# A change to a kernel

A Trainium2 kernel in raw Bass. Each change is traced through the code before it is run; then its result is given, and at the end why.

## The inputs

From the reference program:

~~~python
D_MODEL = 1024
BATCH = 1
SEQ = 256
DEPTH = 2
N_MEM = 256
EPS = 1e-6
ROPE_THETA = 10000.0
ATT_HEADS = 8
ATT_KV_HEADS = 2
ATT_HEAD_DIM = D_MODEL // ATT_HEADS
IDX_HEADS = 4
IDX_DIM = 64
TOPK_MAX = 256
Q_BLOCK = 128
GDN_HEADS = 8
GDN_DK = 128
GDN_DV = 128
CONV_K = 4
CHUNK = 64
XATT_HEADS = 4
XATT_HEAD_DIM = D_MODEL // XATT_HEADS
FF_DIM = -(-8 * D_MODEL // (3 * 256)) * 256
A_Q = ATT_HEADS * ATT_HEAD_DIM
A_KV = ATT_KV_HEADS * ATT_HEAD_DIM
I_Q = IDX_HEADS * IDX_DIM
I_K = IDX_DIM
I_W = IDX_HEADS
B_QK = GDN_HEADS * GDN_DK
B_V = GDN_HEADS * GDN_DV
B_QKV = 2 * B_QK + B_V
B_A = GDN_HEADS
B_B = GDN_HEADS
G_A = A_Q
G_B = B_V
IN_SPLITS = (A_Q, A_KV, A_KV, I_Q, I_K, I_W, B_QKV, B_A, B_B, G_A, G_B)
IN_COLS = A_Q + 2 * A_KV + I_Q + I_K + I_W + B_QKV + B_A + B_B + G_A + G_B
kernel_name = "hybrid_dsa_gdn_parallel_block"
_drawn_inputs = setup_inputs
def setup_inputs(seed: int = 0) -> dict:
    key = jax.random.key(seed)
    ks = jax.random.split(key, 24)
    f32 = jnp.float32
    def dense(k, shape, fan_in):
        return jax.random.normal(k, shape, f32) * (fan_in ** -0.5)
    def gain(k):
        return 1.0 + 0.02 * jax.random.normal(k, (DEPTH, D_MODEL), f32)
    x = jax.random.normal(ks[0], (BATCH, SEQ, D_MODEL), f32)
    mem = jax.random.normal(ks[1], (BATCH, N_MEM, D_MODEL), f32)
    offsets = jax.random.randint(ks[2], (BATCH, 1), 0, 1024, dtype=jnp.int32)
    positions = offsets + jnp.arange(SEQ, dtype=jnp.int32)[None, :]
    dt = jnp.exp(jax.random.uniform(ks[6], (DEPTH, GDN_HEADS), f32,
                                    jnp.log(0.001), jnp.log(0.1)))
    return {
        "x": x,
        "mem": mem,
        "positions": positions,
        "norm_mix_pre": gain(ks[3]),
        "w_in": dense(ks[4], (DEPTH, D_MODEL, IN_COLS), D_MODEL),
        "conv_w": 0.5 * jax.random.normal(ks[5], (DEPTH, CONV_K, B_QKV), f32),
        "a_log": jnp.log(jax.random.uniform(ks[7], (DEPTH, GDN_HEADS), f32, 1.0, 16.0)),
        "dt_bias": dt + jnp.log(-jnp.expm1(-dt)),
        "gdn_norm": 1.0 + 0.02 * jax.random.normal(ks[8], (DEPTH, GDN_DV), f32),
        "w_out": dense(ks[9], (DEPTH, A_Q, D_MODEL), A_Q),
        "norm_mix_post": gain(ks[10]),
        "norm_x_pre": gain(ks[11]),
        "norm_mem": gain(ks[12]),
        "w_xq": dense(ks[13], (DEPTH, D_MODEL, D_MODEL), D_MODEL),
        "w_xkv": dense(ks[14], (DEPTH, D_MODEL, 2 * D_MODEL), D_MODEL),
        "w_xo": dense(ks[15], (DEPTH, D_MODEL, D_MODEL), D_MODEL),
        "norm_x_post": gain(ks[16]),
        "norm_ffn_pre": gain(ks[17]),
        "w_gu": dense(ks[18], (DEPTH, D_MODEL, 2 * FF_DIM), D_MODEL),
        "w_down": dense(ks[19], (DEPTH, FF_DIM, D_MODEL), FF_DIM),
        "norm_ffn_post": gain(ks[20]),
    }
def setup_inputs(seed=0):
    import zlib
    import numpy as np
    out = dict(_drawn_inputs(seed))
    spreads = {}
    factors = {'norm_x_pre': 3.009, 'norm_x_post': 2.948, 'norm_ffn_post': 3.622}
    for name, (base, spread) in spreads.items():
        noise = np.random.default_rng([zlib.crc32(name.encode()), seed]).standard_normal(out[name].shape)
        drawn = base * np.exp(spread * noise) if base else spread * noise
        out[name] = __import__('jax').numpy.asarray(drawn.astype(out[name].dtype))
    for name, factor in factors.items():
        out[name] = (out[name] * factor).astype(out[name].dtype)
    return out
~~~

## The kernel

This version passes the check below. Parts that the changes do not touch are left out, as marked.

~~~python
from contextlib import ExitStack
import numpy as np
import concourse.bass as bass
from concourse import mybir
ALU = mybir.AluOpType
ACT = mybir.ActivationFunctionType
AX_X = mybir.AxisListType.X
F32 = mybir.dt.float32
F32R = mybir.dt.float32r
BF16 = mybir.dt.bfloat16
I32 = mybir.dt.int32
P = 128
D = 1024
KT = D // P
S = 256
TILES = S // P
# ... lines 17 to 23 left out
G_HEADS = 8
# ... lines 25 to 30 left out
SIZES = dict(q=HEADS * DH, k=KV_HEADS * DH, v=KV_HEADS * DH, iq=IDX_HEADS * IDX_DIM, ik=IDX_DIM, iw=IDX_HEADS,
             bq=D, bk=D, bv=D, ba=G_HEADS, bb=G_HEADS, ga=D, gb=D)
# ... lines 33 to 54 left out
RAWS, HIGHS = 5, 4
# ... lines 56 to 83 left out
        self.after = {}
        self.layer = 0
class Steps:
    def __init__(self, plan, sem, name):
        self.plan, self.sem, self.name, self.count = plan, sem, name, 0
    def mark(self, what):
        self.count += 1
        self.plan.marks[self.name, self.plan.layer, what] = self.count
        return 1
    def at(self, layer, what):
        return self.sem, self.plan.marks.get((self.name, layer, what), 1)
def program(nc, plan, x_in, mem_in, pos_in, weights, params, pre_gains, post_gains, consts, consts_b, m_dram, t_dram, out):
    with ExitStack() as ctx:
        top = [SBUF_START]
        def sb(name, cols, dt=F32, at=None, skip=0):
# ... lines 99 to 124 left out
        gates_t = sb("gates", 2 * D * TILES)
# ... lines 126 to 141 left out
        after_t = sb("after", P, F32R)
        g_round_t = sb("g_round", 16, F32R)
        g_high_t, g_low_t = sb("g_high", 2048, F32R, vx_t), sb("g_low", 2048, F32R, attn_t)
        gain_t = sb("post_gain", D, F32, rc_t)
        y_high_t, y_low_t = sb("y_high", D * TILES, F32R, rb_t), sb("y_low", D * TILES, F32R, decay_t)
        ox_high_t, ox_low_t = sb("ox_high", D * TILES, F32R, attn_t), sb("ox_low", D * TILES, F32R, m_t)
        ff_t = sb("ff", 2 * 3 * 512, F32R, gates_t)
# ... lines 149 to 151 left out
        feat = lambda t: t[:, 0:D * TILES].rearrange("p (k t) -> p k t", t=S)
        mem_feat, kx, y = feat(mem_feat_t), feat(kx_t), feat(y_t)
        h = feat(h_both_t), feat(h_both_t[:, D * TILES:])
# ... lines 155 to 162 left out
        after = const_t[:, C_AFTER:C_AFTER + P]
# ... lines 164 to 170 left out
        gates = gates_t[:, :].rearrange("p (k t) -> p k t", t=S)
# ... lines 172 to 179 left out
        iq = rb_t[:, 0:512].rearrange("p (b t) -> p b t", b=2)
# ... lines 181 to 185 left out
        q = gates_t[:, 0:2048].rearrange("p (h t) -> p h t", h=HEADS)
        ff_tok = ra_t[:, 0:512]
        in_halves = lambda ap: ap.rearrange("p (b t) -> p b t", b=2)
        ff_sum = {"gate": in_halves(y_t[:, 0:512]), "up": in_halves(y_t[:, 512:1024])}
# ... lines 190 to 204 left out
        own = y_t[:, 1280:1792].rearrange("p (h n) -> p h n", h=4)
        v_new = grp(decay_t)
        k_dec = h_t[:, 0:1024].rearrange("p (h n) -> p h n", h=G_HEADS)
        state = h_t[:, 1024:2048].rearrange("p (h n) -> p h n", h=G_HEADS)
        o_tok = grp(m_t)
# ... lines 210 to 215 stand in the diff
        tiny_at = [0]
        def tiny(n):
            tiny_at[0] += n
            assert tiny_at[0] <= 480
            return tiny_t[:, tiny_at[0] - n:tiny_at[0]]
# ... lines 221 to 240 left out
        oss, oscale = two(), two()
# ... lines 242 to 251 left out
        slots = steps("slots")
# ... lines 253 to 262 left out
        act_gate = steps("act_gate")
# ... lines 264 to 272 left out
        dve_att = steps("dve_att")
        dve_gdn = steps("dve_gdn")
# ... lines 275 to 285 left out
        def bank(what):
            return psum[:, plan.banks.get((plan.layer, what), 0), :]
# ... lines 288 to 297 left out
        def cols(ap, n):
            m = ap.shape[-1]
            return ap.unsqueeze(2).broadcast_to([P, m, n])
# ... lines 301 to 318 left out
        def highs(act, done, upto):
            for n in range(done[0], min(upto, TOTAL)):
                act.wait_ge(raw_loaded[n % RAWS], 16 * (n // RAWS + 1))
                if n >= HIGHS:
                    act.wait_ge(slots.sem, n - HIGHS + 1)
# ... lines 324 to 349 left out
        def ahead(what, extra):
            return plan.after.get((plan.layer, what), 0) + extra
        block = ctx.enter_context(nc.Block())
        @block.sync
        def _(sp):
# ... lines 355 to 363 left out
            for n in range(RAWS, TOTAL):
                sp.wait_ge(slots.sem, n - RAWS + 1)
# ... lines 366 to 373 left out
        def _(pe):
# ... lines 375 to 384 left out
            for layer in range(DEPTH):
                plan.layer = layer
                last = {}
                turn = [0]
                used = [FIRST_AT[layer]]
                def mark(done, what):
                    plan.after[layer, what] = used[0]
                    return done.mark(what)
                def claim(what, reader, banks=range(7), turns=True):
                    b = min(banks, key=lambda b: ((b - turn[0]) % 8))
                    if turns:
                        turn[0] = (b + 1) % 8
                    if b in last:
                        pe.wait_ge(*last[b][0].at(layer, last[b][1]))
                    last[b] = reader
                    plan.banks[layer, what] = b
                    return psum[:, b, :]
# ... lines 402 to 419 left out
                def wide(key, act, reader, banks=range(7), waits={}):
                    o = claim(key, reader, banks)
                    for b in range(2):
                        mm = wide_half(o[:, b * S:(b + 1) * S], HALF_AT[(layer,) + key + (b,)], act, {} if b else waits)
                        mm.then_inc(slots.sem, mark(slots, key if b else (key, "first")))
                def wide_pair(part, i):
                    for b in range(2):
# ... lines 427 to 431 left out
                        mm.then_inc(slots.sem, mark(slots, (part, i) if b else ((part, i), "first")))
                def keys_half(i, b, at):
                    o = claim(("xk", i, b), (act_copy, ("xk", i, b)), (at,))
                    wide_half(o[:, 0:S], HALF_AT[layer, "xk", i, b], mem_gain).then_inc(slots.sem, mark(slots, ("xk", i, b)))
                def tall(part, i, act, outs, halves=range(2), waits={}):
                    for b in halves:
                        if b in waits:
                            pe.wait_ge(*waits[b])
                        w = weights_here(HALF_AT[layer, part, i, b])
                        for c in range(TILES):
                            for k2 in range(2):
                                k = 4 * (i % 2) + 2 * b + k2
                                mm = product(outs[c], pick(act, lambda t: t[:, k, c * P:(c + 1) * P]),
                                             pick(w, lambda t: t[:, k2 * 512:(k2 + 1) * 512]), k == 0, k == KT - 1)
                            if c == 0 and i == 3 and b == 1:
                                mm.then_inc(pe_out.sem, mark(pe_out, part))
                        mm.then_inc(slots.sem, mark(slots, (part, i) if b else ((part, i), "first")))
                def tall_end(part, i, act, outs):
                    w = []
                    for c in range(TILES):
                        for b in range(2):
# ... lines 453 to 458 left out
                            if c == 1:
                                mm.then_inc(slots.sem, mark(slots, (part, i) if b else ((part, i), "first")))
                        if c == 0:
                            mm.then_inc(pe_out.sem, mark(pe_out, part))
                def two_by_tile(part, act, outs):
                    w = []
                    for c in range(TILES):
                        for i in (2, 3):
                            for b in range(2):
# ... lines 468 to 473 left out
                                if c == 1:
                                    mm.then_inc(slots.sem, mark(slots, (part, i) if b else ((part, i), "first")))
# ... lines 476 to 509 left out
                wide(("iq", 0), h, (dve_rope, "iq"), (4,), waits={4: dve_part.at(layer, ("h_low", "mix", 1, 1))})
                o = claim(("small", 0), (dve_rope, "ik"), (5,))
                wide_half(o[:, 0:S], HALF_AT[layer, "small", 0, 0], h).then_inc(slots.sem, mark(slots, ("small", 0)))
# ... lines 513 to 519 left out
                for b in range(2):
# ... lines 521 to 527 left out
                    mm.then_inc(slots.sem, mark(slots, ("v", 0) if b else ("v", "first")))
                wide(("q", 0), h, (dve_rope, ("q", 0)))
                pe.wait_ge(*dve_rope.at(layer, "iq"))
# ... lines 531 to 549 left out
                def gram(kind, g, other, banks):
                    c, hh = g // 2, g % 2
# ... lines 552 to 578 left out
                for i in range(4):
                    wide(("bk", i), h, (dve_conv, ("tap", 0, i)))
# ... lines 581 to 595 left out
                for i in range(4):
                    wide(("bq", i), h, (dve_conv, ("tap", 0, 4 + i)))
# ... lines 598 to 614 left out
                for i in range(4):
                    wide(("bv", i), h, (dve_conv, ("tap", 0, 8 + i)), ((2, 3, 4, 0)[i],))
# ... lines 617 to 624 left out
                turn[0] = 3
                hold("t_block", (5, 6), (act_gdn, "t_block"))
                beside = range(5)
                pe.wait_ge(*dve_conv.at(layer, ("silu", 7)))
                for g in range(4):
                    gram("kq", g, 8, beside)
                    wide(("ga", g), h, (act_gate, ("ga", g)), beside)
                def attended():
                    pe.wait_ge(*act_att.at(layer, ("pt1", 1)))
                    pe.wait_ge(*act_copy.at(layer, "v"))
                    for j in range(HEADS // 2):
                        what = ("att", j)
                        grp_kv = 2 * j // (HEADS // KV_HEADS)
                        o = claim(what, (dve_att, what), beside)
                        pe.matmul(o, v_tok[:, 0, grp_kv * DH:(grp_kv + 1) * DH], pt0[:, 2 * j:2 * j + 2, :],
                                  start=True, stop=False, skip_group_check=True)
                        o2 = o.rearrange("p (h t) -> p h t", h=2)
                        mm = pe.matmul(o2[:, :, P:S], v_tok[:, 1, grp_kv * DH:(grp_kv + 1) * DH], pt1[:, 2 * j:2 * j + 2, :],
# ... lines 643 to 649 stand in the diff
                    what = ("v_tok", g)
                    o = claim(what, (dve_gdn, what), beside)
                    if g == 0:
                        pe.wait_ge(*dve_conv.at(layer, ("silu", 11)))
                    for i in range(4):
                        tr = pe.transpose(o[:, i * P:(i + 1) * P], conv[:, 16 + 4 * hh + i, c * P:(c + 1) * P], ident)
                    tr.then_inc(pe_gdn.sem, mark(pe_gdn, what))
                for hh in range(2):
                    what = ("k_tok", hh)
                    o = claim(what, (dve_gdn, what), ((4, 0)[hh],), hh == 0)
                    for i in range(4):
                        tr = pe.transpose(o[:, i * P:(i + 1) * P], conv[:, 4 * hh + i, 0:P], ident)
                    tr.then_inc(pe_gdn.sem, mark(pe_gdn, what))
                pe.wait_ge(low_loaded, 16 * BLOCKS * (layer + 1))
                steps_done, memory_at = [0], [None, None]
                memory_keys = ([("xk", 2, 1)] if layer == 0 else []) + both("xk", 3)
                def memory_steps(n):
                    for s in range(steps_done[0], steps_done[0] + n):
                        half, k = divmod(s, KT)
                        key = memory_keys[half]
                        if k == 0:
# ... lines 671 to 680 left out
                        if k == KT - 1:
                            mm.then_inc(slots.sem, mark(slots, {("xk", 3, 0): (("xk", 3), "first"), ("xk", 3, 1): ("xk", 3)}.get(key, key)))
# ... lines 683 to 783 left out
                    read_out(g)
                def values(i, halves=range(2)):
                    if i % 2 == 0 and 0 in halves:
                        xv[i // 2] = [claim(("xv", c, i // 2), (act_copy, ("xv", c, i // 2)), (i + c,)) for c in range(TILES)]
                    tall("xv", i, mem_gain, xv[i // 2], halves)
                xv = {}
# ... lines 790 to 795 stand in the diff
                        for g in (j // 2, 2 + j // 2):
                            pe.wait_ge(*dve_gdn.at(layer, ("o_norm", g)))
                    for i in range(2):
                        hd = 2 * j + i
                        for c in range(TILES):
# ... lines 801 to 808 stand in the diff
                banks = [y_half("out", 0)]
                for i in range(4):
                    if i == 2:
                        banks.append(y_half("out", 1))
                    tall("out", i, y_parts, banks[i // 2], waits=y_low_of(i) if i < 2 else {})
                values(1, (1,))
                values(2)
                values(3, (0,))
                norm_transposes("x")
                values(3, (1,))
# ... lines 819 to 828 left out
                def cross_transposes(hd):
                    what = ("xpt", hd)
                    o = claim(what, (act_att, what), (6 + hd % 2,))
                    pe.wait_ge(*dve_att.at(layer, ("px", hd)))
# ... lines 833 to 847 left out
                def cross_query(hd):
                    wide(("xq", hd), h, (act_copy, ("xq", hd)), (4 + hd % 2,), {} if hd else {4: dve_part.at(layer, ("h_low", "x", 1, 1))})
# ... lines 850 to 869 left out
                banks = y_banks("xo")
                for i in range(4):
                    if i < 2:
                        pe.wait_ge(*dve_part.at(layer, ("ox_low", 2 * i + 1)))
                    if layer + 1 < DEPTH:
                        (tall_end if i == 3 else tall)("xo", i, ox, banks[i // 2])
# ... lines 876 to 878 left out
                        two_by_tile("xo", ox, banks[1])
                if layer + 1 < DEPTH:
                    next_done, next_at = [0], [claim(("nk", 0), (act_copy, ("nk", 0)), (2,)), None]
                    def next_keys(n):
                        for s in range(next_done[0], next_done[0] + n):
# ... lines 884 to 890 left out
                            if k == KT - 1:
                                mm.then_inc(slots.sem, mark(slots, ("nk", 0) if half else (("nk", 0), "first")))
# ... lines 893 to 895 left out
                def down(i):
                    pe.wait_ge(*dve_part.at(layer, ("ff_low", i)))
                    for k in range(2):
# ... lines 899 to 903 left out
                        mm.then_inc(slots.sem, mark(slots, ("down", i) if k else (("down", i), "first")))
                def down_end(i):
                    pe.wait_ge(*dve_part.at(layer, ("ff_low", i)))
                    w = []
                    for c in range(TILES):
                        for half in range(2):
                            for k in range(2):
# ... lines 911 to 914 left out
                                if c == 1 and half == 1:
                                    mm.then_inc(slots.sem, mark(slots, ("down", i) if k else (("down", i), "first")))
                            if (c, half) != (1, 1):
                                mm.then_inc(pe_out.sem, mark(pe_out, ("down", c, half)))
                def first_slot():
# ... lines 920 to 964 left out
                    for b in range(2):
# ... lines 966 to 969 left out
                        four("gate", 1, b, 1, 0).then_inc(slots.sem, mark(slots, ("gate", 0) if b else (("gate", 0), "first")))
                    weights_here(HALF_AT[layer, "up", 0, 1])
                    four("up", 0, 1, 0, 1)
                    for b in range(2):
                        four("up", 1, b, 0, 0)
                        four("up", 1, b, 0, 1)
                        four("up", 1, b, 1, 0).then_inc(slots.sem, mark(slots, ("up", 0) if b else (("up", 0), "first")))
# ... lines 977 to 984 left out
                def first_gate():
# ... lines 986 to 1000 left out
                    mm.then_inc(slots.sem, mark(slots, (("gate", 0), "first")))
                    wide_half(o[:, S:2 * S], HALF_AT[layer, "gate", 0, 1], h).then_inc(slots.sem, mark(slots, ("gate", 0)))
# ... lines 1003 to 1012 left out
                        wide(("gate", i), h, (dve_ff, ("silu", i)), (2,) if i == 1 and by_tile else range(4))
# ... lines 1014 to 1023 left out
        def _(act):
            act.dma_start(const_t[:, 0:N_FIRST], consts[:, 0:N_FIRST]).then_inc(consts_loaded, 16)
            act.dma_start(param_t[:, :], params[0]).then_inc(param_loaded, 16)
            for c in range(TILES):
                act.wait_ge(mem_loaded[c], 16)
                nc.scalar.activation(xn[:, c, :], mem_block(kx_t)[:, c, :], ACT.Square, scale=D ** -0.5, accum_out=ss[:, c:c + 1]).then_inc(mem_act, 1)
            act.dma_start(pre_gain_t[:, :], pre_gains[0:1, :].broadcast_to([P, D])).then_inc(pre_loaded, 16)
# ... lines 1031 to 1045 left out
            for layer in range(DEPTH):
                plan.layer = layer
                high_parts = lambda upto: highs(act, done, upto + HIGHS - 3)
# ... lines 1049 to 1075 left out
                def norms_by_tile():
                    half_squares("x", "xo")
                    act.wait_ge(*pe_out.at(layer, "xo"))
# ... lines 1079 to 1084 left out
                    act.wait_ge(*slots.at(layer, ("xo", 3)))
# ... lines 1086 to 1100 left out
                def half_squares(part, product):
                    high_parts(ahead((product, 1), 3))
                    act.wait_ge(*slots.at(layer, (product, 1)))
# ... lines 1104 to 1106 left out
                def post_and_pre_norm(part, product, row, which):
# ... lines 1108 to 1110 left out
                    for c in range(TILES):
# ... lines 1112 to 1122 left out
                        else:
                            act.wait_ge(*slots.at(layer, (product, LAST[product])))
# ... lines 1125 to 1150 left out
                if layer == 0:
                    highs(act, done, HIGHS)
                    for j in range(4):
                        act.wait_ge(mem_low_ready, 2 * j + 2)
                        nc.scalar.activation(flat(mem_feat[:, 2 * j:2 * j + 2, :]), psum[:, 4 + j, :], ACT.Copy).then_inc(mem_act, 1)
# ... lines 1156 to 1180 left out
                nc.scalar.activation(beta, small[:, :, 12:20], ACT.Tanh, scale=0.5).then_inc(act_gdn.sem, act_gdn.mark("beta"))
                nc.scalar.activation(a_exp, param_t[:, R_ALOG:R_ALOG + 8], ACT.Exp).then_inc(act_gdn.sem, act_gdn.mark("a"))
                act.wait_ge(*dve_gate.at(layer, "abs"))
                nc.scalar.activation(ga_e, ga_abs, ACT.Exp, scale=-1.0).then_inc(act_gdn.sem, act_gdn.mark("e"))
# ... lines 1185 to 1198 left out
                for c in range(TILES):
                    for hh in range(2):
# ... lines 1201 to 1203 left out
                        nc.scalar.activation(flat(decay[:, 2 * c + hh, :, :]), bank(what), ACT.Exp).then_inc(act_gdn.sem, act_gdn.mark(what))
# ... lines 1205 to 1207 left out
                def conv_last_tap(j):
                    key = CONV_SLOTS[j]
                    high_parts(ahead(key, 2 if j == 10 else 3))
                    act.wait_ge(*slots.at(layer, key))
                    for b in range(2):
                        nc.scalar.activation(conv[:, 2 * j + b, :], bank(key)[:, b * S:(b + 1) * S], ACT.Copy,
                                             scale=tap(3, 2 * j + b)).then_inc(act_conv.sem, act_conv.mark(("conv", j, b)))
                def conv_tanh(j):
# ... lines 1216 to 1218 left out
                    nc.scalar.activation(th[:, j % 2, :], flat(conv[:, 2 * j:2 * j + 2, :]), ACT.Tanh, scale=0.5)\
                        .then_inc(act_conv.sem, act_conv.mark(("tanh", j)))
                def conv_square(j):
# ... lines 1222 to 1224 left out
                    nc.scalar.activation(sq[:, j % 2, :], flat(conv[:, 2 * j:2 * j + 2, :]), ACT.Square)\
# ... lines 1226 to 1235 left out
                for c in range(TILES):
                    keys, n_h = (c + 1) * P, 4 // (c + 1)
                    for j in range(HEADS // n_h):
                        high_parts(ahead(("scores", c, j), 3))
                        act.wait_ge(*dve_att.at(layer, ("max", c, j)))
                        for i in range(n_h):
                            hd = n_h * j + i
                            ins = nc.scalar.activation((p0, p1)[c][:, hd, :], bank(("scores", c, j))[:, i * keys:(i + 1) * keys], ACT.Exp,
                                                       bias=nmx[:, c, hd:hd + 1], scale=DH ** -0.5, accum_out=psumr[:, c, hd:hd + 1])
                        ins.then_inc(act_att.sem, act_att.mark(("scores", c, j)))
                def normalise(c, j):
                    n_h = 4 // (c + 1)
                    act.wait_ge(*dve_att.at(layer, ("inv", c, j)))
                    for hd in range(n_h * j, n_h * (j + 1)):
                        pr = (p0, p1)[c][:, hd, :]
                        ins = nc.scalar.activation(pr, pr, ACT.Copy, scale=pinv[:, c, hd:hd + 1])
# ... lines 1252 to 1265 left out
                for j in range(HEADS // 2):
                    copy(flat(pt0[:, 2 * j:2 * j + 2, :]), bank(("pt0", j)), pe_att, ("pt0", j), act_att, ("pt0", j), 2)
# ... lines 1268 to 1270 left out
                high_parts(ahead(("bv", 2), 3))
                for j in range(HEADS // 4):
                    copy(flat(pt1[:, 4 * j:4 * j + 4, :]), bank(("pt1", j)), pe_att, ("pt1", j), act_att, ("pt1", j), 2)
# ... lines 1274 to 1277 left out
                act.dma_start(vx_t[0:SOLVERS, 1024:2048], m_dram).then_inc(m_gathered, 16)
                def gate(part, i, block0):
                    high_parts(ahead((part, i), 3))
                    act.wait_ge(*slots.at(layer, (part, i)))
                    nc.scalar.activation(flat(gates[:, block0 + 2 * i:block0 + 2 * i + 2, :]), bank((part, i)), ACT.Tanh, scale=0.5)\
                        .then_inc(act_gate.sem, act_gate.mark((part, i)))
# ... lines 1284 to 1290 stand in the diff
                        high_parts(ahead(("gb", 1), 1))
                        act.wait_ge(*act_gdn.at(layer, "t_block_low"))
                        act.dma_start(t_dram[SOLVERS:2 * SOLVERS, :], sq_t[SOLVERS:2 * SOLVERS, :]).then_inc(low_stored, 16)
                        nc.scalar.activation(t_block, t_psum, ACT.Copy).then_inc(act_gdn.sem, act_gdn.mark("t_block"))
                        act.wait_ge(*act_gdn.at(layer, "t_block"))
                        act.dma_start(t_dram[0:SOLVERS, :], sq_t[0:SOLVERS, :]).then_inc(up_stored, 16)
# ... lines 1297 to 1322 left out
                for g in range(2):
                    copy(flat(state[:, 4 * g:4 * g + 4, :]), bank(("state", g)), pe_gdn, ("state", g), act_gdn, ("state", g), 2)
                for g in range(4):
                    high_parts(ahead(("o", g), 2))
# ... lines 1327 to 1334 left out
                high_parts(ahead(("xk", 3), 4))
                for j in range(G_HEADS // 2):
                    act.wait_ge(*dve_gdn.at(layer, ("y", j)))
                    nc.scalar.activation(flat(y_parts[0][:, 2 * j:2 * j + 2, :]), bank(("yb", j)), ACT.Copy)\
                        .then_inc(act_part.sem, act_part.mark(("y", j)))
                    if j == 0 and layer > 0:
                        high_parts(ahead(("xk", 3), 5))
# ... lines 1342 to 1344 left out
                def cross_query(hd):
                    copy(flat(qx[:, 2 * hd:2 * hd + 2, :]), bank(("xq", hd)), slots, ("xq", hd), act_copy, ("xq", hd), scale=-X_DH ** -0.5)
                def cross_exp(hd):
                    high_parts(ahead(("xs", hd), 3))
                    act.wait_ge(*dve_att.at(layer, ("xmax", hd)))
                    for c in range(TILES):
                        ins = nc.scalar.activation(px[:, c, hd, :], bank(("xs", hd))[:, c * S:(c + 1) * S], ACT.Exp,
                                                   bias=nmx[:, c, hd:hd + 1], scale=-1.0, accum_out=psumr[:, c, hd:hd + 1])
# ... lines 1353 to 1387 left out
                for i in range(FF_SLOTS):
                    high_parts(ahead(("gate", i), 1 if i == 0 and layer + 1 == DEPTH else 3))
                    act.wait_ge(*(dve_ff.at(layer, ("sum", "gate", i)) if in_pairs(i) else slots.at(layer, ("gate", i))))
                    if i >= 2:
                        act.wait_ge(*dve_ff.at(layer, ("silu", i - 2)))
                    nc.scalar.activation(tanh_of(i), slot_of("gate", i), ACT.Tanh, scale=0.5).then_inc(act_ff.sem, act_ff.mark(("tanh", i)))
                    high_parts(ahead(("up", i), 3))
                    if i >= 3:
                        act.wait_ge(*slots.at(layer, ("down", i - 3)))
# ... lines 1397 to 1408 left out
        def _(pool):
            pool.wait_ge(consts_loaded, 16)
            for c in range(TILES):
                pool.wait_ge(mem_act, c + 1)
                nc.gpsimd.tensor_tensor(rs[:, c:c + 1], ss[:, c:c + 1], eps_col, ALU.add).then_inc(mem_pool, 1)
# ... lines 1414 to 1419 left out
            for layer in range(DEPTH):
                plan.layer = layer
                def rsqrt(sums, r, ready, what, name, more=eps_col):
                    pool.wait_ge(*ready.at(layer, what))
                    nc.gpsimd.tensor_tensor(r, sums, more, ALU.add).then_inc(pool_norm.sem, pool_norm.mark(("mean", name)))
                    pool.wait_ge(*pool_norm.at(layer, ("mean", name)))
                    nc.gpsimd.tensor_tensor(r, r, neghalf[:, 0:1], ALU.pow).then_inc(pool_norm.sem, pool_norm.mark(name))
                def prenorm(which, more=None, tiles=range(TILES)):
                    for c in tiles:
# ... lines 1429 to 1431 left out
                        nc.gpsimd.tensor_tensor(more_x[:, c:c + 1], ss_a[:, c:c + 1], eps_col, ALU.add).then_inc(pool_norm.sem, pool_norm.mark(("half_x", which, c)))
# ... lines 1433 to 1455 left out
                for c in range(TILES):
                    for hh in range(2):
                        low_parts(ahead(("decay", c, hh), 3))
                        pool.wait_ge(*act_gdn.at(layer, ("decay", c, hh)))
                        one_group = decay[:, 2 * c + hh, :, :]
                        nc.gpsimd.affine_select(one_group, one_group, [[0, 4], [1, P]], ALU.is_ge, 0.0, 0, -1)\
                            .then_inc(pool_gdn.sem, pool_gdn.mark(("decay", c, hh)))
# ... lines 1463 to 1472 left out
                for g in range(4):
                    c, hh = g // 2, g % 2
# ... lines 1475 to 1496 left out
        def _(dve):
# ... lines 1498 to 1546 left out
            for layer in range(DEPTH):
                plan.layer = layer
                def link(ins, done, name):
                    ins.then_inc(done.sem, done.mark(name))
                    dve.wait_ge(*done.at(layer, name))
# ... lines 1552 to 1624 left out
                def rotate(what, key, out, blocks, cos, half, name, buf):
# ... lines 1626 to 1628 left out
                    dve.wait_ge(*slots.at(layer, key))
# ... lines 1630 to 1637 left out
                def rotate_ik():
# ... lines 1639 to 1648 left out
                    V.tensor_tensor(ik[64:P], src, tmp, ALU.add).then_inc(dve_rope.sem, dve_rope.mark("ik_upper"))
# ... lines 1650 to 1743 left out
                def row_max(scores, c, h0, n_h, scale, name):
                    link(V.tensor_reduce(mx[:, c, h0:h0 + n_h], scores, AX_X, ALU.max), dve_att, ("mx", name))
                    V.tensor_scalar(nmx[:, c, h0:h0 + n_h], mx[:, c, h0:h0 + n_h], -scale, None, ALU.mult)\
                        .then_inc(dve_att.sem, dve_att.mark(name))
# ... lines 1748 to 1756 left out
                for c in range(TILES):
                    for j in range(2 * (c + 1)):
                        h0, n_h = 4 // (c + 1) * j, 4 // (c + 1)
                        dve.wait_ge(*act_att.at(layer, ("scores", c, j)))
                        V.reciprocal(pinv[:, c, h0:h0 + n_h], psumr[:, c, h0:h0 + n_h]).then_inc(dve_att.sem, dve_att.mark(("inv", c, j)))
# ... lines 1762 to 1774 left out
                def gram(kind, g, dst, scale):
                    c, hh = g // 2, g % 2
                    low_parts(ahead((kind, g), 2))
                    dve.wait_ge(*pool_gdn.at(layer, ("decay", c, hh)))
# ... lines 1779 to 1824 left out
                for j in range(HEADS // 2):
                    low_parts(ahead(("ga", j), 2))
                    dve.wait_ge(*act_gate.at(layer, ("ga", j)))
                    low_parts(ahead(("att", j), 2))
                    dve.wait_ge(*pe_att.at(layer, ("att", j)))
                    V.scalar_tensor_tensor(out=flat(y[:, 2 * j:2 * j + 2, :]), in0=flat(gates[:, 2 * j:2 * j + 2, :]), scalar=1.0,
                                           in1=bank(("att", j)), op0=ALU.add, op1=ALU.mult).then_inc(dve_att.sem, dve_att.mark(("att", j)))
                def by_head(out, what, scale, name):
                    low_parts(ahead(what, 2))
                    dve.wait_ge(*pe_gdn.at(layer, what))
                    V.tensor_tensor(out, bank(what).rearrange("p (h n) -> p h n", h=4), cols(scale, P), ALU.mult)\
# ... lines 1836 to 1866 left out
                def o_mean(g):
                    c, hh = g // 2, g % 2
                    s4 = slice(4 * hh, 4 * hh + 4)
                    dve.wait_ge(*act_gdn.at(layer, ("o_sq", g)))
                    link(V.tensor_reduce(oss[:, c, s4], th[:, g % 2, :].rearrange("p (h n) -> p h n", h=4), AX_X, ALU.add), dve_gdn, ("oss", g))
                    V.scalar_tensor_tensor(out=oscale[:, c, s4], in0=oss[:, c, s4], scalar=1.0 / DH, in1=o_eps[:, c, s4],
                                           op0=ALU.mult, op1=ALU.add).then_inc(dve_gdn.sem, dve_gdn.mark(("o_mean", g)))
# ... lines 1874 to 1878 left out
                o_mean(0)
                for g in range(2):
                    by_head(sq[:, g, :].rearrange("p (h n) -> p h n", h=4), ("qs", g), e_cum[:, 4 * g:4 * g + 4], ("qs", g))
                for g in range(2):
                    by_head(v_new[:, 2 + g, :, :], ("solved", 2 + g), d_k[:, 1, 4 * g:4 * g + 4], ("v_new", 2 + g))
# ... lines 1884 to 1890 stand in the diff
                    dve.wait_ge(*pe_gdn.at(layer, ("o", g)))
                    V.tensor_tensor(bank(("o", g)), bank(("o", g)), sq[:, g % 2, :], ALU.add)\
                        .then_inc(dve_gdn.sem, dve_gdn.mark(("o", g)))
# ... lines 1894 to 1900 stand in the diff
                    V.tensor_tensor(flat(y_parts[1][:, 2 * j:2 * j + 2, :]), bank(("yb", j)),
                                    flat(y_parts[0][:, 2 * j:2 * j + 2, :]).bitcast(F32), ALU.subtract).then_inc(dve_part.sem, dve_part.mark(("y_low", j)))
# ... lines 1903 to 1912 stand in the diff
                        y_low(j - 1)
                        y_low(j)
                postnorm("mix", "out", 0)
                prenorm("x", 1)
                def x_max(hd):
                    low_parts(ahead(("xs", hd), 2))
                    dve.wait_ge(*pe_x.at(layer, ("xs", hd)))
                    V.tensor_reduce(nmx[:, :, hd], bank(("xs", hd)).rearrange("p (c s) -> p c s", c=TILES), AX_X, ALU.min)\
                        .then_inc(dve_att.sem, dve_att.mark(("xmax", hd)))
                def x_normalise(hd):
                    dve.wait_ge(*act_att.at(layer, ("xs", hd)))
                    link(V.reciprocal(pinv[:, :, hd], psumr[:, :, hd]), dve_att, ("xinv", hd))
                    V.tensor_tensor(px[:, :, hd, :], px[:, :, hd, :], cols(pinv[:, :, hd], S), ALU.mult)\
                        .then_inc(dve_att.sem, dve_att.mark(("px", hd)))
                def ox_low(hd):
                    low_parts(ahead(("ox", hd), 2))
                    dve.wait_ge(*act_att.at(layer, ("ox", hd)))
                    V.tensor_tensor(flat(ox[1][:, 2 * hd:2 * hd + 2, :]), bank(("ox", hd)), flat(ox[0][:, 2 * hd:2 * hd + 2, :]).bitcast(F32), ALU.subtract)\
# ... lines 1931 to 1942 left out
                if layer + 1 < DEPTH:
                    postnorm("x", "xo", 1)
                    prenorm("ffn", 2)
                else:
                    postnorm("x", "xo", 1, between=norms_by_tile)
                    h_low("ffn", 0)
                    low_parts(ahead("xo", 3))
                    norm_tile("ffn", 1)
                    low_parts(ahead("xo", 4))
                    h_low("ffn", 1)
                for i in range(FF_SLOTS):
                    turned = i == 0 and layer + 1 == DEPTH
                    paired = in_pairs(i)
                    low_parts(ahead(("gate", i), 0 if turned else 3))
                    if paired:
                        dve.wait_ge(*slots.at(layer, ("gate", i)))
                        V.tensor_reduce(ff_sum["gate"], ff_pair("gate"), AX_X, ALU.add).then_inc(dve_ff.sem, dve_ff.mark(("sum", "gate", i)))
                    dve.wait_ge(*act_ff.at(layer, ("tanh", i)))
                    link(V.scalar_tensor_tensor(out=silu_of(i), in0=tanh_of(i), scalar=1.0, in1=slot_of("gate", i),
                                                op0=ALU.add, op1=ALU.mult), dve_ff, ("silu", i))
                    low_parts(ahead(("up", i), 2))
                    dve.wait_ge(*slots.at(layer, ("up", i)))
                    if paired:
                        link(V.tensor_reduce(ff_sum["up"], ff_pair("up"), AX_X, ALU.add), dve_ff, ("sum", "up", i))
# ... lines 1967 to 1977 left out
CONV_SLOTS = [(part, i) for part in ("bk", "bq", "bv") for i in range(4)]
LAST = {"out": 3, "xo": 3, "down": FF_SLOTS - 1}
def mem_block(t):
    return t[:, :].rearrange("p (c d) -> p c d", c=TILES)
def flat(ap):
    return ap.rearrange("p a b -> p (a b)")
# ... lines 1984 to 2001 left out
def lay_out(inputs):
    w = {k: np.asarray(v) for k, v in inputs.items()}
    stream = np.zeros((TOTAL, P, HALF), np.float32)
    def blocks(m):
        return m.reshape(-1, P, m.shape[1]).transpose(1, 0, 2)
    for layer in range(DEPTH):
# ... lines 2008 to 2017 stand in the diff
            name = "xk" if name == "nk" else name
            to = stream[n]
            if name == "small":
                piece = blocks(np.concatenate([tokenwise, np.zeros((D, 64 - TOKENWISE), np.float32), part("ik")], 1))
                to.reshape(P, KT, P)[:, :, 0:piece.shape[2]] = piece
            elif name == "v":
                to[:] = blocks(part("v")[512 * b:512 * (b + 1)]).reshape(P, HALF)
            elif name in ("gate", "up") and i == 0 and layer + 1 == DEPTH:
                to[:] = blocks(mats[name][512 * b:512 * (b + 1), 0:256]).reshape(P, HALF)
            elif name == "down":
                to[:] = w["w_down"][layer][256 * i + P * b:256 * i + P * (b + 1)]
            elif name in tall:
                row = 512 * (i % 2) + 256 * b
                to[:] = blocks(tall[name][row:row + 256, 512 * (i // 2):512 * (i // 2 + 1)]).reshape(P, HALF)
            else:
                col = 256 * i + P * b
                to[:] = blocks(mats[name][:, col:col + P]).reshape(P, HALF)
    params = np.zeros((DEPTH + 1, P, N_PARAM), np.float32)
    for layer in range(DEPTH):
        p = params[layer]
        taps = w["conv_w"][layer].reshape(CONV_K, 3, D)[:, [1, 0, 2]]
# ... lines 2039 to 2043 left out
    post = np.zeros((3 * DEPTH, D), np.float32)
    pre = np.zeros((3 * DEPTH + 1, D), np.float32)
    for layer in range(DEPTH):
# ... lines 2047 to 2051 left out
def kernel(**inputs):
# ... lines 2053 to 2059 left out
    for _ in range(2):
# ... lines 2061 to 2063 left out
        out = nc.dram_tensor("out", (S, D), F32, kind="ExternalOutput").ap()
# ... lines 2065 to 2068 left out
~~~

## The check

Each version is built for the chip and then run in the instruction-level simulator with its race detector on. The run must end, and the outputs must be finite and agree with the reference within bounds. A version can fail by a data race, a semaphore race, a deadlock, NaN or inf, wrong values, a read of memory that it has not written, or a refusal by the build. The simulator fills memory that was never written with NaN and refuses most reads of bytes that still belong to an earlier tile.

## Change 1, to the kernel above

~~~diff
--- before.py
+++ after.py
@@ -210,6 +210,7 @@
         kT = kd_t[:, :].rearrange("p (g t) -> p g t", g=KV_HEADS)
         v_tok = v_t[:, :].rearrange("p (c d) -> p c d", c=TILES)
         sel_bias = selb_t[:, :].rearrange("p (c s) -> p c s", c=TILES)
+        gate_tok = gates_t[:, 2048:4096].rearrange("p (g n) -> p g n", g=4)
         qx = gates_t[:, 0:2048].rearrange("p (k t) -> p k t", t=S)
         px = gates_t[:, 2048:4096].rearrange("p (c h s) -> p c h s", c=TILES, h=X_HEADS)
         pxt = decay_t[:, :].rearrange("p (b h t) -> p b h t", b=TILES, h=X_HEADS)
@@ -643,7 +644,9 @@
                                        start=False, stop=True, skip_group_check=True)
                         mm.then_inc(pe_att.sem, mark(pe_att, what))
                 for g in range(4):
-                    wide(("gb", g), h, (act_gate, ("gb", g)), beside)
+                    if g % 2 == 0:
+                        gate_banks = [claim(("gb", c, g // 2), (act_gate, ("gb", c, g // 2)), beside) for c in range(TILES)]
+                    tall("gb", g, h, gate_banks)
                     if g == 0:
                         attended()
                     c, hh = g // 2, g % 2
@@ -790,6 +793,8 @@
                 memory_steps(KT * len(memory_keys) - steps_done[0])
                 values(0, (0,) if layer == 0 else (0, 1))
                 for j in range(G_HEADS // 2):
+                    if j == 2:
+                        values(*((0, (1,)) if layer == 0 else (1, (0,))))
                     what = ("yb", j)
                     o = claim(what, (dve_part, ("y_low", j)), ((4, 2, 5, 3)[j],))
                     if j % 2 == 0:
@@ -801,8 +806,7 @@
                             tr = pe.transpose(o[:, i * S + c * P:i * S + (c + 1) * P], o_tok[:, 2 * c + hd // 4, hd % 4, :], ident)
                     tr.then_inc(pe_gdn.sem, mark(pe_gdn, what))
                 if layer == 0:
-                    values(0, (1,))
-                values(1, (0,))
+                    values(1, (0,))
                 y_half = lambda part, half: [claim((part, c, half), (dve_norm, ("x", part, c)), (4 + 2 * c + half,)) for c in range(TILES)]
                 y_banks = lambda part: [y_half(part, half) for half in range(2)]
                 y_low_of = lambda i: {b: dve_part.at(layer, ("y_low", 2 * i + b)) for b in range(2)}
@@ -1284,7 +1288,12 @@
                 for i in range(4):
                     gate("ga", i, 0)
                 for i in range(4):
-                    gate("gb", i, 8)
+                    high_parts(ahead(("gb", i), 3))
+                    act.wait_ge(*slots.at(layer, ("gb", i)))
+                    if i % 2 == 1:
+                        for c in range(TILES):
+                            nc.scalar.activation(gate_tok[:, 2 * c + i // 2, :], bank(("gb", c, i // 2)), ACT.Tanh, scale=0.5)\
+                                .then_inc(act_gate.sem, act_gate.mark(("gb", c, i // 2)))
                     if i == 0:
                         act.wait_ge(*dve_gdn.at(layer, "t_block"))
                         nc.scalar.activation(t_block_low, t_psum.rearrange("p j i -> p i j"), ACT.Copy).then_inc(act_gdn.sem, act_gdn.mark("t_block_low"))
@@ -1884,7 +1893,11 @@
                 def o_norm(g):
                     c, hh = g // 2, g % 2
                     dve.wait_ge(*pool_gdn.at(layer, ("o_scale", g)))
-                    V.tensor_tensor(o_tok[:, g, :, :], bank(("o", g)).rearrange("p (h n) -> p h n", h=4), cols(oscale[:, c, 4 * hh:4 * hh + 4], P), ALU.mult)\
+                    o = bank(("o", g))
+                    by_heads = o.rearrange("p (h n) -> p h n", h=4)
+                    link(V.tensor_tensor(by_heads, by_heads, cols(oscale[:, c, 4 * hh:4 * hh + 4], P), ALU.mult), dve_gdn, ("o_scaled", g))
+                    dve.wait_ge(*act_gate.at(layer, ("gb", c, hh)))
+                    V.scalar_tensor_tensor(out=flat(o_tok[:, g, :, :]), in0=gate_tok[:, g, :], scalar=1.0, in1=o, op0=ALU.add, op1=ALU.mult)\
                         .then_inc(dve_gdn.sem, dve_gdn.mark(("o_norm", g)))
                 o_mean(1)
                 for g in (2, 3):
@@ -1894,7 +1907,7 @@
                 o_norm(0)
                 for g in (2, 3):
                     o_mean(g)
-                for g in (1, 2, 3):
+                for g in (2, 1, 3):
                     o_norm(g)
                 def y_low(j):
                     dve.wait_ge(*act_part.at(layer, ("y", j)))
@@ -1903,10 +1916,7 @@
                 for j in range(G_HEADS // 2):
                     low_parts(ahead(("yb", j), 2))
                     dve.wait_ge(*pe_gdn.at(layer, ("yb", j)))
-                    dve.wait_ge(*act_gate.at(layer, ("gb", j)))
                     o = bank(("yb", j))
-                    link(V.scalar_tensor_tensor(out=o, in0=flat(gates[:, 8 + 2 * j:10 + 2 * j, :]), scalar=1.0,
-                                                in1=o, op0=ALU.add, op1=ALU.mult), dve_gdn, ("yb", j))
                     V.scalar_tensor_tensor(out=o, in0=o, scalar=half_gdn, in1=flat(y[:, 2 * j:2 * j + 2, :]), op0=ALU.mult, op1=ALU.add)\
                         .then_inc(dve_gdn.sem, dve_gdn.mark(("y", j)))
                     if j % 2 == 1:
@@ -2008,10 +2018,10 @@
         w_in = w["w_in"][layer]
         part = lambda name: w_in[:, COL[name]:COL[name] + SIZES[name]]
         tokenwise = np.concatenate([part("iw"), part("ba"), part("bb")], 1)
-        mats = {**{k: part(k) for k in ("iq", "k", "q", "bq", "bk", "bv", "ga", "gb")},
+        mats = {**{k: part(k) for k in ("iq", "k", "q", "bq", "bk", "bv", "ga")},
                 "xk": w["w_xkv"][layer][:, 0:D], "xq": w["w_xq"][layer],
                 "gate": w["w_gu"][layer][:, 0:FF], "up": w["w_gu"][layer][:, FF:]}
-        tall = {"out": w["w_out"][layer], "xo": w["w_xo"][layer], "xv": w["w_xkv"][layer][:, D:]}
+        tall = {"gb": part("gb"), "out": w["w_out"][layer], "xo": w["w_xo"][layer], "xv": w["w_xkv"][layer][:, D:]}
         for n, (at, name, i, b) in enumerate(ORDER):
             if at + (name == "nk") != layer:
                 continue
~~~

### Trace

1. The diff in order.
- Line 213: `gate_tok`, a view of `gates_t[:, 2048:4096]` as four groups of 512.
- PE 643: `wide(("gb", g), ...)` becomes two `claim`s from `beside` at even g, plus `tall("gb", g, h, gate_banks)`. This touches PSUM banks, `slots`, `pe_out`.
- PE 790 and 801: `values(...)` halves move to j == 2.
- ACT 1284: `gate("gb", i, 8)` becomes a wait for each slot, with two tanh per odd i and marks `("gb", c, half)`.
- DVE 1884 and 1894: `o_norm` scales in PSUM, links, waits for the gate and multiplies into `o_tok`; the order becomes 0, 2, 1, 3.
- DVE 1903: the gate wait and multiply leave the `yb` loop.
- Host: `gb` moves from `mats` to `tall`.

2. `gate_tok` bytes. The old gb blocks 8 to 15 of `gates` (256 columns each) are columns 2048 to 4095, so the same bytes change layout only. `q` and the ga blocks lie in 0:2048. Group index 2 * c + half gives 0, 2 for half 0 and 1, 3 for half 1, so four distinct 512-column groups are all written by ACT. No overlap with ga.

3. Weight layout and product. Host: `row = 512 * (i % 2) + 256 * b`, columns `512 * (i // 2)`. PE: `k = 4 * (i % 2) + 2 * b + k2`. For i = 0, b = 0: k = 0, 1 and rows 0 to 255. For i = 1, b = 1: k = 6, 7 and rows 768 to 1023. They agree. Output is [128 tokens, 512 columns], one 2 KiB bank. `start` at k == 0 comes with i even and b = 0; `stop` with k == 7 at i odd and b = 1. So one accumulation group spans two values of g. It is a full-bank group, and by the Trainium skill's PSUM page another `first_mm` in that bank and quadrant would destroy it; whether the banks stay untouched between g = 0 and g = 1 is therefore the question for the next steps.

4. Who claims between the two halves of that group? PE order for g = 0: claim `("gb", 0, 0)`, claim `("gb", 1, 0)`, `tall("gb", 0, ...)`, then `if g == 0: attended()`, then claim `("v_tok", 0)`. Only after this does g = 1 run `tall("gb", 1, h, gate_banks)`.
`attended()` runs `for j in range(HEADS // 2)`. HEADS is in lines left out, but `ATT_HEADS = 8` gives four trips, each `o = claim(what, (dve_att, what), beside)`. So six claims with `turns` on precede `v_tok`, and `beside = range(5)`.

5. How does `claim` choose? `b = min(banks, key=lambda b: ((b - turn[0]) % 8))`, then `turn[0] = (b + 1) % 8`. With banks 0 to 4 this is a plain cycle: after bank 4, turn is 5, and the keys for 0 to 4 are 3, 4, 5, 6, 7, so bank 0 comes next. Nothing skips a bank whose group is open. The start for gb depends on `gram("kq", ...)`, whose claims are in lines left out. If each claims once, eight claims from turn 3 take 3, 4, 0, 1, 2, 3, 4, 0, leaving turn 1. Then:
- gb c = 0: bank 1
- gb c = 1: bank 2
- att 0: bank 3
- att 1: bank 4
- att 2: bank 0
- att 3: bank 1

Another start shifts all six alike: the sixth claim in a cycle of five always returns to the first one's bank. The conclusion does not rest on the unseen lines.

6. What does att 3 wait for? `if b in last: pe.wait_ge(*last[b][0].at(layer, last[b][1]))`, with `last[1] = (act_gate, ("gb", 0, 0))`. ACT marks that name inside `if i % 2 == 1`, at i = 1, after `act.wait_ge(*slots.at(layer, ("gb", 1)))`. With act_gate counted from the ga marks 1 to 4, `("gb", 0, 0)` is 5 and `("gb", 1, 0)` is 6 in layer 0. At i = 0 ACT does no act_gate increment, so the count rests at 4 until slot `("gb", 1)` arrives.
That slot's increment is `mm.then_inc(slots.sem, mark(slots, (part, i) ...))` in `tall("gb", 1, ...)` with b = 1, which stands on PE behind `attended()`. Could PE reach it past the wait? The wait is in PE's own instruction stream and the gb 1 matmuls come later in that stream; the skill's TensorE page allows only a pull-ahead of weight loads, and keeps matmuls in program order. So PE waits for ACT at 5, ACT waits for PE's slot, and neither can move.

7. Could the value 5 be satisfied by something else, or the default of 1 be used? `at` falls back to 1 only when a name is missing from `plan.marks`; `for _ in range(2)` builds twice, so the second build has the name that ACT marked in the first. The printed act_gate marks are only ga and gb. In the old code each gb bank was released by its own slot, so the same cycle of claims was harmless; here the release of the first gb bank moved later, to slot `("gb", 1)`. No closing line exists.

8. The remaining places. `o_norm`: `by_heads` in PSUM times an SBUF scale, then `in0` SBUF and `in1` PSUM, so one PSUM tensor input each, as the PSUM page requires; the `link` orders the read after write, and the act_gate wait names marks that ACT makes. The order 0, 2, 1, 3 fits PE's waits for groups 0 and 2 at j = 0, then 1 and 3 at j = 2.

9. The removed `dve.wait_ge(*act_gate.at(layer, ("gb", j)))` goes with the removed multiply, and its replacement is in `o_norm`. After removal `o` is written by PE's transposes and DVE alone waits on `("yb", j)`. That closes.

10. Moved `values`: in layer 0, half (0, 1) runs at j == 2 and (1, 0) after the loop, so the stream order xv 0.0, 0.1, 1.0 stays. In layer 1, (1, 0) moves ahead of yb 2. No new claim arises, since i = 0 without half 0 and i = 1 claim nothing. The extra `pe_out` increment at i = 3 carries its own mark, so later counts shift together. Whether DVE's `low_parts` runs far enough ahead lies partly in lines left out, and comes later than the stop in step 6.

11. Weighing: the circular wait comes in layer 0, at att 3, on every schedule, before any `o_norm` or output. No refusal of an operand was found that would precede it. Forecast: PE stops on act_gate while ACT stops on slot `("gb", 1)`, a deadlock.

Verdict before the run: it deadlocks (chance of passing: 4 in 100).

### Result

The version deadlocked.

~~~text
DeadlockException: Deadlock detected!
simulate(): machine quiescent with 38 timeline(s) still parked — deadlock:
  core 0 I-10672: parked on SemWait { wait: SyncWait { sync_type: semaphore, id: 132, ant_name: Some("pe_att"), wait_mode: sem_ge_imm, wait_value: Some(16), wait_reg: None }, receive_overhead_ns: 35 }
  core 0 I-11979: parked on SemWait { wait: SyncWait { sync_type: semaphore, id: 132, ant_name: Some("pe_att"), wait_mode: sem_ge_imm, wait_value: Some(16), wait_reg: None }, receive_overhead_ns: 7 }
[cut]
~~~

## Trying a fix

Steps 5 and 6 found this fault. Both printed lines, I-10672 and I-11979, park on `pe_att` at 16, likely att 3's mark; the other timelines are cut. The four att claims must leave the interval between the two halves of the gb accumulation group.

~~~diff
--- before.py
+++ after.py
@@ -644,10 +644,9 @@
                                        start=False, stop=True, skip_group_check=True)
                         mm.then_inc(pe_att.sem, mark(pe_att, what))
+                attended()
                 for g in range(4):
                     if g % 2 == 0:
                         gate_banks = [claim(("gb", c, g // 2), (act_gate, ("gb", c, g // 2)), beside) for c in range(TILES)]
                     tall("gb", g, h, gate_banks)
-                    if g == 0:
-                        attended()
                     c, hh = g // 2, g % 2
                     what = ("v_tok", g)
~~~

All att claims now precede the gb claims. Between the halves of each gb group only one `v_tok` claim remains, and six claims still precede it, so later turns keep their places. The second gb bank now waits for DVE's att 0, which needs ga gates and `low_parts`, neither behind gb slots. The new risks are an unseen reliance on gb 0 before attention, and a fault in `o_norm` or the moved `values` that the deadlock hid. Chance of passing: 77 in 100.

The patched version passed the check.

The run confirms that with the `att` claims ahead of the gate pair the program ends with outputs in bounds; the patched version was not run on a chip. It cures the fault and keeps the change. It gives up gb 0's matmuls ahead of attention, and gb's second bank now waits for DVE's att 0. "must leave the interval" is too strong: att claims that skip the open banks would do. The forecast's "neither behind gb slots" guessed at the left-out `low_parts`.

## Why change 1 failed

The deciding rule is the code's own waits: `claim` waits for the bank's last reader, and a bank whose reader is released only by later work of the same queue cannot be claimed again before that work.

The passing kernel had the same cycle, but one `gb` bank per trip, so `("v_tok", 0)` was the sixth claim and ACT released that bank after slot `("gb", 0)` alone. A chip would hang too, since the Trainium skill's TensorE page keeps matmuls in program order and pulls only weight loads ahead.

The trace in hindsight. Steps 5 and 6 decided it, and they hold. Step 5's starting bank rested on left-out claims inside `gram`, but its conclusion does not depend on the start. Step 4 took `HEADS` as 8 from `ATT_HEADS`, and step 7's two builds rest on a partly printed loop. The doubt in step 10 about `low_parts` was not reached in the failing run; the patched version keeps the moved `values` and passes.

To carry over. When an accumulation group is stretched over several loop trips and its bank is released only at the end, count every rotating bank claim issued between its first and last matmul. If one returns to that bank, its wait needs work that stands behind it in the same queue.
